# A change to a kernel

A Trainium2 kernel in raw Bass. Each change is traced through the code before it is run; then its result is given, and at the end why.

## The inputs

From the reference program:

~~~python
D_MODEL = 1024
BATCH = 1
SEQ = 256
DEPTH = 2
CHUNK = 64
MIX_WIDTH = D_MODEL
A_HEADS = 4
A_DK = 128
A_DV = 128
B_HEADS = 4
B_DK = 64
B_DV = 128
GLA_RANK = 16
GLA_TAU = 16.0
C_HEADS = 4
C_DK = 64
C_DV = 128
ROPE_BASE = 10000.0
D_WIDTH = 512
D_BLOCKS = 8
D_BLOCK_DIM = D_WIDTH // D_BLOCKS
D_CONV = 4
RGLRU_C = 8.0
MOE_GROUPS = 4
MOE_EXPERTS_PER_GROUP = 8
MOE_N_EXPERTS = MOE_GROUPS * MOE_EXPERTS_PER_GROUP
MOE_TOPK = 2
MOE_DFF = 512
N_EVEN = (DEPTH + 1) // 2
N_ODD = DEPTH // 2
EPS = 1e-6
EVEN_SPLITS = (A_HEADS * A_DK, A_HEADS * A_DK, A_HEADS * A_DV, A_HEADS * A_DV,
               B_HEADS * B_DK, B_HEADS * B_DK, B_HEADS * B_DV, GLA_RANK, B_HEADS * B_DV)
EVEN_IN = sum(EVEN_SPLITS)
ODD_SPLITS = (C_HEADS * C_DK, C_HEADS * C_DK, C_HEADS * C_DV, C_HEADS * C_DV, D_WIDTH, D_WIDTH)
ODD_IN = sum(ODD_SPLITS)
kernel_name = 'hybrid_hgrn2_gla_retnet_rglru_hmoe'
~~~

The reference program's inputs, by name, type and shape:

~~~text
x: float32 [1, 256, 1024]
norm_mix: float32 [2, 1024]
norm_ffn: float32 [2, 1024]
norm_final: float32 [1024]
even_w_in: float32 [1, 1024, 3600]
hgrn_lb_logits: float32 [3, 512]
hgrn_norm_w: float32 [1, 512]
gla_w_up: float32 [1, 16, 256]
gla_b_up: float32 [1, 256]
gla_norm_w: float32 [1, 512]
even_w_out: float32 [1, 1024, 1024]
odd_w_in: float32 [1, 1024, 2560]
ret_norm_w: float32 [1, 512]
conv_w: float32 [1, 4, 512]
conv_b: float32 [1, 512]
rglru_w_r: float32 [1, 8, 64, 64]
rglru_b_r: float32 [1, 512]
rglru_w_i: float32 [1, 8, 64, 64]
rglru_b_i: float32 [1, 512]
rglru_lambda: float32 [1, 512]
odd_w_out: float32 [1, 1024, 1024]
moe_w_group: float32 [2, 1024, 4]
moe_b_group: float32 [2, 4]
moe_w_expert: float32 [2, 1024, 32]
moe_b_expert: float32 [2, 32]
moe_w1: float32 [2, 32, 1024, 512]
moe_w3: float32 [2, 32, 1024, 512]
moe_w2: float32 [2, 32, 512, 1024]
~~~

## The kernel

This version passes the check below. Parts that the changes do not touch are left out, as marked.

~~~python
from contextlib import ExitStack
import numpy as np
import concourse.bass as bass
from concourse import mybir
F32 = mybir.dt.float32
F32R = mybir.dt.float32r
I32 = mybir.dt.int32
U8 = mybir.dt.uint8
BF16 = mybir.dt.bfloat16
ACT = mybir.ActivationFunctionType
ALU = mybir.AluOpType
AX = mybir.AxisListType
P = 128
T = 256
TT = T // P
D = 1024
KC = D // P
EPS = 1e-6
HEADS = 4
CONV = 4
RG_C = 8.0
NG, NE_G = 4, 8
NE = NG * NE_G
ROUTE = NG + NE
FF = 512
PASS = 32
Q = P // PASS
SLOTS = 3
SLOT = 3 * D * FF // P
PIECE = KC * 512
ORDER = (2, 0, 1)
HALF = PIECE // 2
# ... lines 33 to 39 stand in the diff
TURN_BANKS = (6, 7, 1, 3)
ROUTE_BANKS = ((0, 2, 4), (0, 1, 2))
X_BANK = 4
ROW_BANK = 7
LAG = 2
UNITS = ((1, 0), (1, PIECE), (1, 2 * PIECE), (0, 0))
STEPS = tuple([(n, u, h) for n, u in order for h in range(1 if n == "b_low" else 2)] for order in (
# ... lines 47 to 50 left out
def last_step(l, name):
    return max(i for i, step in enumerate(STEPS[l], 1) if step[0] == name)
# ... lines 53 to 63 left out
    at, out = 0, {}
# ... lines 65 to 68 left out
def shape_constants():
    p = np.arange(P)
    half = 32
# ... lines 72 to 93 left out
class Staged:
    def __init__(self, sem, each):
        self.sem, self.each = sem, each
    def at(self, stage, value):
        return self.sem, self.each * stage + value
def trunk(nc, x_in, even_w_in, even_w_out, odd_w_in, odd_w_out, gla_w_up, rglru_w_r, rglru_w_i,
# ... lines 100 to 103 left out
    assert n_lent <= PIECE
    vec_at, n_vec = places(VECTORS)
    with ExitStack() as ctx:
        def sb(name, shape, dt=F32):
            return ctx.enter_context(nc.sbuf_tensor(name, shape, dt))
        def sem(name):
            return ctx.enter_context(nc.semaphore(name))
        low_banks = ctx.enter_context(nc.psum_tensor("low_banks", [P, Q, 512], F32))
        sums_of_x = ctx.enter_context(nc.psum_tensor("sums_of_x", [P, Q, 512], F32))
        bank = [low_banks[:, q, :] for q in range(Q)] + [sums_of_x[:, q, :] for q in range(Q)]
        def x_half(h):
            return sums_of_x[:, 2 * h:2 * h + 2, :].rearrange("p q (a t) -> p a q t", a=TT)
        def chunk_in_bank(k):
# ... lines 117 to 130 stand in the diff
        root = sb("root", [P, 2])
        scale = sb("scale", [P, 2])
        scale_2 = sb("scale_2", [P, 2])
        lb_e = sb("lb_e", [P, 3, 4])
        lb_t = sb("lb_t", [P, 3, 4])
        head_ss = sb("head_ss", [P, 16])
        head_r = sb("head_r", [P, 16])
        head_m = sb("head_m", [P, 8])
        lent_from = -(-nc.sbuf_base // 32) * 32
        lent = sb("lent", [P, PIECE])
        w_rg = lent[:, lent_at["w_rg"][0]:lent_at["w_rg"][0] + 1024].rearrange("p (g m c) -> p g m c", g=2, m=4)
        sp = sb("sp", [P, 8, 4])
        counts = sb("counts", [1, NE], I32)
        zeros = sb("zeros", [P, T], BF16)
        spare = sb("spare", [P, 4])
        w_cols = sb("w_cols", [P, 2 * KC])
        def const(name, a=0, b=None):
            at, w = (kept_at if name in KEPT else lent_at)[name]
# ... lines 149 to 166 stand in the diff
            return vecs[:, at + a:at + (w if b is None else b)]
        ident = const("ident")
        rests = {unit: nc.alloc_sbuf_tensor_at(f"w_lo{unit}", [P, PIECE], F32R, offset=weights_at + 4 * (UNITS[unit][0] * SLOT + UNITS[unit][1]))
                 for unit in range(len(UNITS))}
        act_lo = nc.alloc_sbuf_tensor_at("act_lo", [P, KC, T], F32R, offset=act_at)
        y_lo = nc.alloc_sbuf_tensor_at("y_lo", [P, KC, T], F32R, offset=y_at)
        w_hi = nc.alloc_sbuf_tensor_at("w_hi", [P, 2, HALF], F32R, offset=weights_at + 4 * PIECE)
        act_hi = nc.alloc_sbuf_tensor_at("act_hi", [P, KC, T], F32R, offset=weights_at + 4 * 2 * PIECE)
        y_hi = nc.alloc_sbuf_tensor_at("y_hi", [P, KC, T], F32R, offset=weights_at + 4 * (2 * PIECE + HALF))
        def work(at, size):
            return weights[:, 2, at:at + size]
# ... lines 178 to 183 left out
        low, w_up = work(10752, T), work(11008, T)
        masks_wide = weights[:, 2, 11264:11264 + len(LEVELS) * P]
        restart, restart_B = decA[1], decB[1]
        def buffer_of(l, i):
            return 2 if STEPS[l][i - 1][1] is None else (i - (l == 0 and i > last_step(0, "b_low"))) % 2
        def step_parts(l, i):
            name, unit, half = STEPS[l][i - 1]
            slot, at = UNITS[unit]
            part = slice(half * HALF, (half + 1) * HALF)
# ... lines 193 to 207 left out
        def first_piece(l, k):
            _, raw_w, lo, hi = step_parts(l, 1 + k // 4)
            part = slice(k % 4 * 512, k % 4 * 512 + 512)
# ... lines 211 to 230 left out
        place = over("y_T", TT, NE)
# ... lines 232 to 236 left out
        silu = over("gates", P)
        hid = over("gates", P)
        hid_T = over("gates", Q, PASS)
        y_tok = over("gates", T)
        ident_loaded, vecs_loaded, route_w_loaded, w_up_loaded = map(sem, ("ident_loaded", "vecs_loaded", "route_w_loaded", "w_up_loaded"))
        w_picked, w_turned, w_cols_set = map(sem, ("w_picked", "w_turned", "w_cols_set"))
        consts_loaded, rg_loaded, final_w_loaded = map(sem, ("consts_loaded", "rg_loaded", "final_w_loaded"))
        x_loaded = [sem(f"x_loaded{a}") for a in range(TT)]
        half_loaded, piece_loaded = {}, {}
        for even, odd, parts in (("a_f", "d_x", 3), ("a_q", None, 2), ("even_out1", "odd_out0", 2)):
            for half in range(parts):
                both = sem(f"loaded_{even}_{odd}_part{half}")
# ... lines 249 to 256 left out
        hi_set, step_done = Staged(sem("hi_set"), len(STEPS[0])), Staged(sem("step_done"), len(STEPS[0]) - 1)
        lo_set = Staged(sem("lo_set"), len(STEPS[0]))
# ... lines 259 to 263 left out
        up_loaded = [sem(f"up_loaded_slot{s}") for s in range(SLOTS)]
        down_loaded = [sem(f"down_loaded_slot{s}") for s in range(SLOTS)]
        masks_loaded = sem("masks_loaded")
        pool_set, vector_step, scalar_step = map(sem, ("pool_set", "vector_step", "scalar_step"))
# ... lines 268 to 280 left out
        x_added = Staged(sem("x_added"), 4)
# ... lines 282 to 284 left out
        x_turned = Staged(sem("x_turned"), 4)
# ... lines 286 to 289 left out
        af_kept, sig_done, aq_kept, bqk_kept, low_kept = map(sem, ("af_kept", "sig_done", "aq_kept", "bqk_kept", "low_kept"))
        aq_scaled, bqk_scaled, dg_scaled = map(sem, ("aq_scaled", "bqk_scaled", "dg_scaled"))
        f_ready, f_logged, key_ready = map(sem, ("f_ready", "f_logged", "key_ready"))
        z_set, z_logged = map(sem, ("z_set", "z_logged"))
        lb_set, lb_exped = map(sem, ("lb_set", "lb_exped"))
        gap_ready_A, gap_exped_A, decayed_A = map(sem, ("gap_ready_A", "gap_exped_A", "decayed_A"))
        gap_ready_B, gap_exped_B, decayed_B = map(sem, ("gap_ready_B", "gap_exped_B", "decayed_B"))
        scores_ready_A, scores_kept_A, cross_kept_A = map(sem, ("scores_ready_A", "scores_kept_A", "cross_kept_A"))
        scores_ready_B, scores_kept_B, cross_kept_B = map(sem, ("scores_ready_B", "scores_kept_B", "cross_kept_B"))
        qk_kept, swapped, rotated = map(sem, ("qk_kept", "swapped", "rotated"))
        dx_kept, dg_kept, conv_done = map(sem, ("dx_kept", "dg_kept", "conv_done"))
        ret_ready, ret_kept, rg_ready, rg_gated = map(sem, ("ret_ready", "ret_kept", "rg_ready", "rg_gated"))
        a_done, th_root, lam_set, lam_exped = map(sem, ("a_done", "th_root", "lam_set", "lam_exped"))
        dg_squared, dg_inner, dg_tanh = map(sem, ("dg_squared", "dg_inner", "dg_tanh"))
# ... lines 304 to 325 left out
        gathered = sem("gathered")
        got_kept = sem("got_kept")
        got_turned = sem("got_turned")
        got_scaled = sem("got_scaled")
# ... lines 330 to 337 stand in the diff
        down_done = sem("down_done")
        y_kept = sem("y_kept")
        scattered = sem("scattered")
        weighed, final_scale, final_set_v = map(sem, ("weighed", "final_scale", "final_set_v"))
        out_stored = sem("out_stored")
# ... lines 343 to 356 stand in the diff
        def over_experts(eng, l, expert, counts_ready, apart=FOURTH + 1):
            if l == 0:
                pass_count[eng.engine] = eng.alloc_register(f"passes_{eng.engine.name}")
                eng.reg_mov(pass_count[eng.engine], 0)
            n = pass_count[eng.engine]
            counts_ready()
            def one(e, like, turn):
                tokens = eng.value_load(counts[0:1, bass.ds(e, 1)], min_val=0, max_val=T)
                def passes(body):
                    with eng.Fori(0, tokens, PASS) as base:
                        body(base, eng.snap(n, min_val=0, max_val=2 * NE * T // PASS))
                        eng.reg_add(n, n, 1)
                expert(e, like, turn, passes)
            for e in range(apart):
                one(e, e, 0)
            with eng.Fori(0, (NE - 1 - apart) // 3) as i:
                for s in range(3):
                    one(3 * i + (apart + s), apart + s, i)
            one(NE - 1, NE - 1, 0)
            return eng.snap(n, min_val=0, max_val=2 * NE * T // PASS)
        block = ctx.enter_context(nc.Block())
        @block.sync
        def _(sp_q):
            def x_tile(a):
                sp_q.dma_start(x[:, a, :], x_in[0, a * P:(a + 1) * P, :]).then_inc(x_loaded[a], 16)
            def piece(name, unit, w_in, cols, width=512):
                slot, at = (2, LOW_AT) if unit is None else UNITS[unit]
                dst = weights[:, slot, at:at + KC * width].rearrange("p (k c) -> p k c", k=KC)
                src = w_in[0, :, cols:cols + width].rearrange("(k p) c -> p k c", k=KC)
                if unit == 0 and name in SPLIT:
                    for half, (first, last) in enumerate(((0, 2), (2, 4), (4, KC))):
                        sp_q.dma_start(dst[:, first:last, :], src[:, first:last, :]).then_inc(half_loaded[name, half][0], 16)
                elif name in SPLIT:
                    for half in range(2):
                        part = slice(half * KC // 2, (half + 1) * KC // 2)
                        sp_q.dma_start(dst[:, part, :], src[:, part, :]).then_inc(half_loaded[name, half][0], 16)
                else:
                    sp_q.dma_start(dst, src).then_inc(piece_loaded[name][0], 16)
            def out_half(name, unit, w_out, first, half):
                slot, at = UNITS[unit]
                dst = weights[:, slot, at + half * HALF:at + (half + 1) * HALF].rearrange("p (k c) -> p k c", k=2)
                first += 2 * half
                src = w_out[0, first * P:(first + 2) * P, :].rearrange("(k p) c -> p k c", p=P)
                sp_q.dma_start(dst, src).then_inc(half_loaded[name, half][0], 16)
            def out_weights(name, unit, w_out, first):
                slot, at = UNITS[unit]
                dst = weights[:, slot, at:at + PIECE].rearrange("p (k c) -> p k c", k=4)
                src = w_out[0, first * P:(first + 4) * P, :].rearrange("(k p) c -> p k c", p=P)
                sp_q.dma_start(dst, src).then_inc(piece_loaded[name][0], 16)
            passes = sp_q.alloc_register("passes_SP")
            sp_q.reg_mov(passes, 0)
            def up_to(e):
                tokens = sp_q.value_load(counts[0:1, bass.ds(e, 1)], min_val=0, max_val=T)
                with sp_q.Fori(0, tokens, PASS):
                    sp_q.reg_add(passes, passes, 1)
                return sp_q.snap(passes, min_val=1, max_val=2 * NE * T // PASS)
            def load_w(l, e, src, place, loaded):
# ... lines 414 to 483 stand in the diff
            n_first = const_at["before"][0]
            n_lent = const_at["swap"][0]
            sp_q.dma_start(consts[:, 0:2 * P], shape_consts[:, 0:2 * P]).then_inc(ident_loaded, 16)
            sp_q.dma_start(lent[:, lent_at["row_of"][0]:lent_at["row_of"][0] + P + KC], shape_consts[:, 2 * P:n_first]
# ... lines 488 to 494 left out
            for j in range(Q):
# ... lines 496 to 500 left out
            sp_q.dma_start(consts[:, 2 * P:], shape_consts[:, n_first:n_lent]).then_inc(consts_loaded, 16)
            sp_q.wait_ge(*step_done.at(0, last_step(0, "a_f")))
            piece("b_v", 0, even_w_in, C["b_v"])
            sp_q.wait_ge(*step_done.at(0, last_step(0, "a_q")))
# ... lines 505 to 511 stand in the diff
            out_weights("even_out0", 0, even_w_out, 0)
            sp_q.wait_ge(*step_done.at(0, last_step(0, "a_g")))
            early_up(0)
# ... lines 515 to 532 stand in the diff
            early_up(1)
            sp_q.wait_ge(*step_done.at(1, last_step(1, "d_gate")))
            load_down(1, 2, ORDER[2])
# ... lines 536 to 545 stand in the diff
            load_experts(1)
            sp_q.wait_ge(final_set_v, 1)
            sp_q.dma_start(out[0, P:2 * P, :], tok[:, 1, :]).then_inc(out_stored, 16)
        @block.gpsimd
        def _(pool):
# ... lines 551 to 563 left out
            for g, w in enumerate((rglru_w_r, rglru_w_i)):
                for half in range(2):
                    pool.dma_start(w_rg[64 * half:64 * half + 64, g, :, 64 * half:64 * half + 64],
                                   w[0, half:8:2].rearrange("m d e -> d m e")).then_inc(rg_loaded, 16)
        @block.tensor
        def _(pe):
# ... lines 570 to 588 left out
            def first_channels(l):
                for k in range(KC):
# ... lines 591 to 597 left out
                    if k % 4 == 3:
                        ins.then_inc(step_done.sem, 1)
            def by_channel(l, i, banks, midway=None):
                _, _, lo, hi = step_parts(l, i)
                half = STEPS[l][i - 1][2]
# ... lines 603 to 610 left out
                ins.then_inc(step_done.sem, 1)
            def low_rank():
# ... lines 613 to 621 left out
                ins.then_inc(step_done.sem, 1)
            def by_token(l, i, banks, midway=None):
                _, _, lo, hi = step_parts(l, i)
                half = STEPS[l][i - 1][2]
                pe.wait_ge(*rest_is_set(l, i))
                for a, b in enumerate(banks):
                    if midway and a:
                        midway()
                    for j in range(4):
                        k, cols, rows = half * 4 + j, slice(j * 512, (j + 1) * 512), slice(a * P, (a + 1) * P)
                        ins = three(bank[b][:, :], act_hi[:, k, rows], act_lo[:, k, rows], hi[:, cols], lo[:, cols],
                                    k == 0, k == KC - 1)
                ins.then_inc(step_done.sem, 1)
# ... lines 635 to 656 left out
            def project_out(l, i, first=False, midway=None):
# ... lines 658 to 662 left out
                ins.then_inc(step_done.sem, 1)
            def finish_out(l, i):
# ... lines 665 to 668 left out
                def turn(t, js=range(4)):
                    a, h = GROUPS[t]
                    pe.wait_ge(*x_added.at(l, 2 * h + 2))
# ... lines 672 to 679 left out
                    if js[-1] == 3:
                        ins.then_inc(x_turned.sem, 1)
                def logits_of(g):
                    pe.wait_ge(*x_added.at(l, g + 1))
# ... lines 684 to 717 left out
            def even_mixer():
# ... lines 719 to 732 left out
                pe.wait_ge(w_up_loaded, 16 * Q)
# ... lines 734 to 744 left out
                def scores_A(i):
# ... lines 746 to 762 left out
                    else:
                        for a in range(TT):
                            for h in range(HEADS):
                                part, at = buf[:, h, a * P:(a + 1) * P], (a * HEADS + h) * 64
# ... lines 767 to 769 left out
                def scores_B(i):
# ... lines 771 to 782 left out
                    for a in tiles:
                        for m in range(2):
                            for parity in range(2):
                                rows = slice(64 * parity, 64 * parity + 64)
# ... lines 787 to 832 left out
                project_out(0, 16, first=True, midway=lambda: pe.wait_ge(*proj_kept.at(0, 8)))
# ... lines 834 to 839 left out
            def odd_mixer():
# ... lines 841 to 877 left out
                for b, (s0, t0) in enumerate(((0, 0), (P, P), (0, P))):
                    for m in range(2):
                        for parity in range(2):
                            rows = slice(64 * parity, 64 * parity + 64)
# ... lines 882 to 893 left out
                for a in range(TT):
                    for h in range(HEADS):
                        blocks = [(0, 0)] if a == 0 else [(2, 0), (1, 1)]
                        for j, (b, src) in enumerate(blocks):
                            ins = pe.matmul(bank[2 + a][:, h * P:(h + 1) * P], SCv[:, h % 2, b, h // 2, :],
                                            tok[:, src, h * P:(h + 1) * P], start=(j == 0), stop=(j == len(blocks) - 1))
# ... lines 900 to 902 left out
                project_out(1, 11, first=True)
# ... lines 904 to 907 left out
                project_out(1, 12, midway=turn_retention)
                pe.wait_ge(*y_rest.at(1, 8))
                project_out(1, 13)
                finish_out(1, 14)
# ... lines 912 to 918 stand in the diff
                    begin_sums(4)
                pe.wait_ge(*chosen_set.at(l, 1))
                pe.wait_ge(consts_loaded, 16)
                pe.matmul(bank[0][:, 0:NE], const("before"), chosen[:, 0, :], start=True, stop=True)
                pe.matmul(bank[0][:, NE:2 * NE], const("before"), chosen[:, 1, :], start=True, stop=False)
                pe.matmul(bank[0][:, NE:2 * NE], const("ones"), chosen[:, 0, :], start=False, stop=True)
                pe.matmul(bank[0][:, 64:64 + NE], const("ones"), chosen[:, 0, :], start=True, stop=False)
                pe.matmul(bank[0][:, 64:64 + NE], const("ones"), chosen[:, 1, :], start=False, stop=True).then_inc(ranks_ready.sem, 1)
# ... lines 927 to 933 stand in the diff
                        pe.wait_ge(*mean_set.at(3, 1))
                        keep_warm(4, 2)
                    pe.wait_ge(*x_kept.at(l, 4))
                    pe.wait_ge(*routed.at(l, 2))
                def expert(e, like, turn, passes):
                    last, slot = like == NE - 1, ORDER[like % 3]
# ... lines 940 to 946 stand in the diff
                            for q in range(Q):
                                ins = pe.matmul(bank[0][PASS * q:PASS * (q + 1), 0:T], pick[:, a, :], tok[:, a, q * T:(q + 1) * T],
                                                start=(a == 0), stop=(a == TT - 1), tile_position=(0, PASS * q), skip_group_check=True)
                        ins.then_inc(gathered, 1)
                        pe.wait_ge(spread_set, 2 * n + 2)
                        for a in range(TT):
                            ins = pe.transpose(bank[3][:, T + a * P:T + (a + 1) * P], spread[:, a, :], ident)
                        ins.then_inc(spread_turned, 1)
                        pe.wait_ge(got_kept, n + 1)
                        for s in range(2):
                            ins = pe.transpose(bank[1][:, s * P:(s + 1) * P], got[:, s * P:(s + 1) * P], ident)
                        ins.then_inc(got_turned, 1)
                        pe.wait_ge(got_scaled, n + 1)
                        if last:
# ... lines 961 to 974 stand in the diff
                                                tile_position=(0, PASS * j), skip_group_check=True)
                            if k == KC // 2 - 1:
                                ins.then_inc(up_half_done, 1)
                        ins.then_inc(up_done, 1)
                        pe.wait_ge(spread_kept, n + 1)
                        pe.wait_ge(hid_turned, n + 1)
                        if last:
                            pe.wait_ge(*down_begun.at(l, 16))
                        else:
                            pe.wait_ge(down_loaded[slot], all_down)
                        for c in range(Q):
                            if last and c == Q // 2:
                                pe.wait_ge(down_loaded[slot], all_down)
                            for q in range(Q):
                                ins = pe.matmul(bank[3][PASS * q:PASS * (q + 1), T:2 * T], hid_T[:, c, :],
                                                down[:, c, q * T:(q + 1) * T], start=(c == 0), stop=(c == Q - 1),
                                                tile_position=(0, PASS * q), skip_group_check=True)
                        ins.then_inc(down_done, 1)
                        pe.wait_ge(y_kept, n + 1)
                        for j in range(TT):
                            for q in range(Q):
                                rows = slice(PASS * q, PASS * (q + 1))
                                dst, part = bank[X_BANK + q][:, j * T:(j + 1) * T], slice(j * P, (j + 1) * P)
                                if l == 0:
                                    ins = pe.matmul(dst, y_tok[rows, part], spread_T[rows, :], start=False, stop=True,
                                                    tile_position=(PASS * q, 0), skip_group_check=True)
                                else:
                                    ins = pe.matmul(dst, spread_T[rows, part], y_tok[rows, :], start=False, stop=True,
# ... lines 1003 to 1009 stand in the diff
            turn_tokens()
            keep_warm(4, 3)
            even_mixer()
            route(0)
# ... lines 1014 to 1018 left out
        def _(act):
# ... lines 1020 to 1024 left out
            def f(out_, in_, fn, **kw):
                return act.activation(out_, in_, fn, **kw)
# ... lines 1027 to 1041 left out
            def chunk_hi(l, k):
# ... lines 1043 to 1045 left out
                f(act_hi[:, k, :], chunk_in_bank(k), ACT.Copy, scale=w_cols[:, KC * l + k:KC * l + k + 1]).then_inc(scaled_a.sem, 1)
# ... lines 1047 to 1051 left out
            def finish_mix(l):
                for g in range(4):
                    act.wait_ge(*x_added.at(l, g + 1))
                    chunks = slice(2 * g, 2 * g + (2 if g < 3 else 1))
                    f(squares[:, chunks, :], act_T[:, chunks, :], ACT.Square).then_inc(squared.sem, 1)
                norm_root(2 * l + 1)
                act.activation(spare[:, 1:2], zeros[:, 0:1], ACT.Exp)
            def keep_tokens(l, h):
                for a in range(TT):
                    t = 2 * h + a
                    act.wait_ge(*x_turned.at(l, t + 1 if l == 0 else 2 * h + 2))
# ... lines 1063 to 1073 left out
            def round_step(l, i):
                name, raw_w, _, hi = step_parts(l, i)
                act.wait_ge(*is_loaded(half_loaded[name, STEPS[l][i - 1][2]] if name in SPLIT else piece_loaded[name]))
                before = [j for j in range(1, i) if buffer_of(l, j) == buffer_of(l, i)]
                if before:
                    act.wait_ge(*step_done.at(l, before[-1]))
                act.copy(hi, raw_w).then_inc(hi_set.sem, splits_of(l, i))
            def even_mixer():
# ... lines 1082 to 1087 left out
                act.wait_ge(*step_done.at(0, 4))
# ... lines 1089 to 1091 left out
                def exp_level(i, buf, b_run, ready, done):
# ... lines 1093 to 1095 left out
                    if h == P:
                        first, scale_first = v[:, :, 0:h], 1.0
                        second = b_run.rearrange("p (n c) -> p n c", c=2 * h)[:, :, h:]
                    else:
                        first, scale_first, second = v[:, :, 0:h], -1.0, v[:, :, h:]
                    f(v[:, :, h:], second, ACT.Exp).then_inc(done, 1)
                    f(v[:, :, 0:h], first, ACT.Exp, scale=scale_first).then_inc(done, 1)
# ... lines 1103 to 1106 left out
                def keep(g):
                    act.wait_ge(*step_done.at(0, 9 + 2 * g))
# ... lines 1109 to 1118 left out
                act.wait_ge(*step_done.at(0, 7))
# ... lines 1120 to 1131 left out
                f(gates[:, :, 0:512], gates[:, :, 0:512], ACT.Silu).then_inc(gates_open, 1)
# ... lines 1133 to 1148 left out
                for j, (dst, src) in enumerate(((SB[:, 512:768], bank[6][:, 0:256]), (SB[:, 1280:1536], bank[7][:, 0:256]))):
                    act.wait_ge(scores_ready_B, 2 * (len(LEVELS) + 1) + j + 1)
                    act.copy(dst, src).then_inc(cross_kept_B, 1)
                round_step(0, 16)
                act.wait_ge(*step_done.at(0, 15))
                for a in range(TT):
                    f(gates[:, a, 512:1024], bank[4 + a][:, :], ACT.Silu, scale=scale[:, a:a + 1]).then_inc(proj_kept.sem, 1)
# ... lines 1156 to 1163 left out
            def odd_mixer():
                act.wait_ge(*step_done.at(1, 2))
# ... lines 1166 to 1170 left out
                act.wait_ge(*step_done.at(1, 4))
# ... lines 1172 to 1190 left out
                act.wait_ge(*step_done.at(1, 6))
# ... lines 1192 to 1199 left out
                act.wait_ge(*step_done.at(1, 8))
# ... lines 1201 to 1211 left out
                for a in range(TT):
                    f(gates[:, a, 0:512], bank[a][:, :], ACT.Silu, scale=scale[:, a:a + 1]).then_inc(proj_kept.sem, 1)
# ... lines 1214 to 1223 left out
            def experts(l):
                def expert(e, like, turn, passes):
                    def body(base, n):
                        act.wait_ge(gathered, n + 1)
                        act.copy(got[:, :], bank[0][:, 0:T]).then_inc(got_kept, 1)
# ... lines 1229 to 1235 stand in the diff
                return over_experts(act, l, expert, lambda: act.wait_ge(*routed.at(l, 2)))
            square_tokens()
            first_hi_of(0, (0, 1))
            norm_root(0)
            first_hi_of(0, (2, 3))
# ... lines 1241 to 1244 left out
            for b in range(Q):
# ... lines 1246 to 1273 left out
            for h in range(2):
                if h:
                    act.wait_ge(weighed, 1)
                for a in range(TT):
                    f(tok[:, a, h * 512:(h + 1) * 512].rearrange("p (q t) -> p q t", q=2), x_half(h)[:, a], ACT.Square,
                      scale=D ** -0.5, accum_out=head_ss[:, 2 * h + a:2 * h + a + 1]).then_inc(squared.sem, 1)
# ... lines 1280 to 1286 left out
        def _(dve):
# ... lines 1288 to 1295 left out
            def norm_mean(s):
                dve.wait_ge(*squared.at(s, 4))
                ts(sums[:, :], sums[:, :], 1.0 / D, EPS, ALU.mult, ALU.add).then_inc(mean_set.sem, 1)
# ... lines 1299 to 1337 left out
            def token_scale(l):
# ... lines 1339 to 1341 left out
                for a in range(TT):
                    ts(sumsq[:, a * P:(a + 1) * P], ident, scale[:, a:a + 1], None, ALU.mult).then_inc(row_scaled.sem, 1)
# ... lines 1344 to 1348 left out
            def tokens_mean(s, b):
                dve.wait_ge(*sums_ready.at(s - 1, 1))
                ts(sums[:, :], bank[b][:, 0:TT], 1.0 / D, EPS, ALU.mult, ALU.add).then_inc(mean_set.sem, 1)
# ... lines 1352 to 1364 left out
            def finish_mix(l):
                def add(g):
                    dve.wait_ge(*mix_ready.at(l, g + 1))
                    tt(pair_of(act_T, g), pair_of(x_T, g), pair_in_bank(OUT_BANKS[l][g]), ALU.add).then_inc(x_added.sem, 1)
# ... lines 1369 to 1376 left out
                dve.wait_ge(*x_added.at(l, 4))
# ... lines 1378 to 1419 left out
            def even_mixer():
# ... lines 1421 to 1423 left out
                dve.wait_ge(*step_done.at(0, 2))
# ... lines 1425 to 1449 left out
                def decay(i, buf, k_, q_, exped, done):
# ... lines 1451 to 1453 left out
                    tt(v[:, :, h:], v[:, :, h:], qv[:, :, h:], ALU.mult).then_inc(done, 1)
                    tt(v[:, :, 0:h], v[:, :, 0:h], kv[:, :, 0:h], ALU.mult).then_inc(done, 1)
# ... lines 1456 to 1465 left out
                def keep(i, dst, src, kept):
                    if i == 0:
                        tt(dst.rearrange("p (n t) -> p n t", t=P), src[:, 0:512].rearrange("p (n t) -> p n t", t=P),
                           ident.unsqueeze(1).to_broadcast([P, 4, P]), ALU.mult).then_inc(kept, 1)
# ... lines 1470 to 1473 left out
                    dve.copy_predicated(dst.rearrange("p (n b c) -> p n b c", n=n, c=2 * h)[:, :, :, h:],
                                        mask.unsqueeze(1).to_broadcast([P, n, nb, h]),
                                        src[:, 0:n * 64].rearrange("p (n b c) -> p n b c", n=n, c=h)).then_inc(kept, 1)
# ... lines 1477 to 1497 left out
                dve.wait_ge(*step_done.at(0, 5))
                tt(low, bank[0][:, 0:T], row, ALU.mult).then_inc(low_kept, 1)
# ... lines 1500 to 1542 left out
                def mean_heads(grp):
# ... lines 1544 to 1549 left out
                    part = by_group(head_ss, grp)
                    ts(part, part, 1.0 / P, EPS, ALU.mult, ALU.add).then_inc(heads_mean.sem, 1)
                def norm_heads(grp):
                    dve.wait_ge(*heads_root.at(0, grp + 1))
                    part = by_group(head_r, grp)
# ... lines 1555 to 1575 left out
            def odd_mixer():
# ... lines 1577 to 1627 left out
                for m in range(4):
                    part = slice(m * T, (m + 1) * T)
# ... lines 1630 to 1679 left out
            def route(l):
# ... lines 1681 to 1711 left out
                tt(below, lm, r_tops[:, :, 0:1].to_broadcast([P, TT, NE]), ALU.subtract).then_inc(top_gap.sem, 1)
                dve.wait_ge(vector_step, steps[0])
                tt(chosen[:, :, :], r_left[:, :, 0:NE], lm, ALU.not_equal).then_inc(chosen_set.sem, 1)
# ... lines 1715 to 1724 left out
                dve.tensor_copy(counts[0:1, :], bank[0][0:1, 64:64 + NE]).then_inc(routed.sem, 1)
                stt(place[:, :, :], bank[0][:, 0:2 * NE].rearrange("p (a e) -> p a e", a=TT), 1.0, chosen[:, :, :],
                    ALU.add, ALU.mult).then_inc(routed.sem, 1)
            def experts(l, w):
                def expert(e, like, turn, passes):
                    def body(base, n):
                        numbers = const("iota")[:, bass.ds(base.with_bounds(max_val=T - PASS), PASS)]
                        for a in range(TT):
                            ts(pick[:, a, :], numbers, place[:, a, bass.ds(e, 1)], scale[:, a:a + 1],
                               ALU.is_equal, ALU.mult).then_inc(picked, 1)
                        for a in range(TT):
                            ts(spread[:, a, :].rearrange("p (q s) -> p q s", q=Q), numbers.unsqueeze(1).to_broadcast([P, Q, PASS]),
                               place[:, a, bass.ds(e, 1)], gate[:, a, bass.ds(e, 1)], ALU.is_equal, ALU.mult).then_inc(spread_set, 1)
                        dve.wait_ge(got_turned, n + 1)
                        tt(got_T[:, :, :, :], bank[1][:, 0:T].rearrange("p (s q t) -> p s q t", s=2, q=Q),
# ... lines 1740 to 1747 stand in the diff
                total = over_experts(dve, l, expert, lambda: dve.wait_ge(*routed.at(l, 2)))
                dve.wait_ge(scattered, total)
            norm_columns()
            split_first(0)
            rest_step(0, 3)
# ... lines 1753 to 1814 left out
~~~

## The check

Each version is built for the chip and then run in the instruction-level simulator with its race detector on. The run must end, and the outputs must be finite and agree with the reference within bounds. A version can fail by a data race, a semaphore race, a deadlock, NaN or inf, wrong values, a read of memory that it has not written, or a refusal by the build. The simulator fills memory that was never written with NaN and refuses most reads of bytes that still belong to an earlier tile. The race detector takes semaphore waits and drains, with what follows from them, as order. Queue order serves between TensorE's matmuls and transposes, except in the row-tile case below; on another engine it does not order a compute instruction's write after an earlier compute instruction's read, whatever the distance. It also counts as data races, when nothing orders them, two engines on one PSUM bank and 32-partition quadrant, reads included; two matmuls from different row tiles of one tiling mode into one bank and quadrant; and two Pool instructions in which different Q7 cores both read or both write the same 16 partitions, the cores being counted from each operand's start partition. A wait on an engine's compute instruction covers its earlier compute instructions. Most reads of SBUF or PSUM bytes last written under another tensor's name are refused, padding included.

## Change 1, to the kernel above

~~~diff
--- before.py
+++ after.py
@@ -33,7 +33,6 @@
 LOW_AT = 7680
 LOW = 32
 FOURTH = 3
-STEADY = 7
 LEVELS = (64, 32, 16, 8, 4, 2, 1)
 GROUPS = ((0, 0), (1, 0), (0, 1), (1, 1))
 OUT_BANKS = ((0, 2, 4, 5), (4, 5, 6, 7))
@@ -117,14 +116,16 @@
             return bank[X_BANK + k // 2][:, k % 2 * T:k % 2 * T + T]
         weights_at = -(-nc.sbuf_base // 32) * 32
         weights = sb("weights", [P, SLOTS, SLOT])
+        x_at = -(-nc.sbuf_base // 32) * 32
+        x = sb("x", [P, TT, D])
         act_at = -(-nc.sbuf_base // 32) * 32
         act_T = sb("act_T", [P, KC, T])
+        assert act_at - x_at == 4 * HALF
         y_at = -(-nc.sbuf_base // 32) * 32
         y_T = sb("y_T", [P, KC, T])
         consts = sb("consts", [P, n_kept])
         vecs = sb("vecs", [P, n_vec])
         masks = sb("masks", [P, len(LEVELS) * P], U8)
-        x = sb("x", [P, TT, D])
         tok = sb("tok", [P, TT, D])
         gates = sb("gates", [P, TT, D])
         sums = sb("sums", [P, 2])
@@ -149,18 +150,18 @@
             return (consts if name in KEPT else lent)[:, at + a:at + (w if b is None else b)]
         up_pairs = nc.alloc_sbuf_tensor_at("up_pairs", [P, (lent_from - weights_at) // 4 + PIECE], F32, offset=weights_at)
         lent_place = (lent_from - weights_at) // 4
+        x_place = (x_at - weights_at) // 4
+        def up_slot(e):
+            return ORDER[(e - (e > FOURTH)) % 3]
         def w1_place(e):
-            return ORDER[e % 3] * SLOT
+            return x_place if e == FOURTH else up_slot(e) * SLOT
         def w3_place(e):
-            return lent_place if e == FOURTH else ORDER[(e - (e > FOURTH)) % 3] * SLOT + PIECE
+            return lent_place if e == FOURTH else up_slot(e) * SLOT + PIECE
         def at_place(at):
             return up_pairs[:, at:at + PIECE]
-        def up_swapped(e):
-            return w3_place(e) < w1_place(e)
         def up_view(e):
-            low, high = sorted((w1_place(e), w3_place(e)))
-            first = at_place(low)
-            return bass.AP(first.tensor, first.offset, [first.ap[0], [512, KC], [high - low, 2], [1, 512]])
+            first = at_place(w1_place(e))
+            return bass.AP(first.tensor, first.offset, [first.ap[0], [512, KC], [w3_place(e) - w1_place(e), 2], [1, 512]])
         final_w = y_T[:, KC // 2:, :].rearrange("p k t -> p (k t)")
         def vec(name, a=0, b=None):
             at, w = vec_at[name]
@@ -330,8 +331,8 @@
         spread_turned = sem("spread_turned")
         spread_kept = sem("spread_kept")
         up_done, up_half_done = sem("up_done"), sem("up_half_done")
-        fourth_begun = Staged(sem("fourth_begun"), 16)
-        early_w3 = [sem(f"early_w3_{i}") for i in range(2)]
+        fourth_up = Staged(sem("fourth_up"), 48)
+        sums_begun = sem("sums_begun")
         silu_done = sem("silu_done")
         hid_ready = sem("hid_ready")
         hid_turned = sem("hid_turned")
@@ -343,14 +344,14 @@
         up_begun, down_begun = Staged(sem("up_begun"), 32), Staged(sem("down_begun"), 16)
         def up_count(l, e):
             def of(e):
-                return 16 if FOURTH <= e < STEADY else 32
+                return 64 if e in (1, FOURTH + 1) else 32
+            same = [j for j in range(NE) if j != FOURTH and up_slot(j) == up_slot(e)]
+            return l * sum(map(of, same)) + sum(of(j) for j in same if j <= e)
+        def down_count(l, e):
+            def of(e):
+                return 32 if e == 1 else 16
             same = [j for j in range(NE) if j % 3 == e % 3]
             return l * sum(map(of, same)) + sum(of(j) for j in same if j <= e)
-        def down_count(l, e):
-            same = [j for j in range(NE) if j % 3 == e % 3]
-            return 16 * (l * len(same) + same.index(e) + 1)
-        def w3_early(l, e):
-            return early_w3[e % 2], 32 * l + 16 * ((e - FOURTH) // 2 + 1)
         def by_group(heads, grp):
             return heads[:, :].rearrange("p (a g h) -> p a g h", a=TT, g=2)[:, :, grp, :]
         pass_count = {}
@@ -414,70 +415,83 @@
                 sp_q.dma_start(at_place(place), src[l, bass.ds(e, 1)].rearrange("o (p k) f -> p (o k f)", k=KC)
                                ).then_inc(loaded, 16)
             def load_up(l, e, like):
-                load_w(l, e, moe_w1, w1_place(like), up_loaded[ORDER[like % 3]])
-                load_w(l, e, moe_w3, w3_place(like), up_loaded[ORDER[like % 3]])
-            def load_w3_early(l, e):
-                load_w(l, e, moe_w3, w3_place(e), w3_early(l, e)[0])
+                load_w(l, e, moe_w1, w1_place(like), up_loaded[up_slot(like)])
+                load_w(l, e, moe_w3, w3_place(like), up_loaded[up_slot(like)])
+            def load_half(l, e, src, place, half, loaded):
+                rows = "(p c) d -> p (c d)" if src is moe_w2 else "(p k) f -> p (k f)"
+                part = slice(half * HALF, (half + 1) * HALF)
+                sp_q.dma_start(at_place(place)[:, part], src[l, e].rearrange(rows, p=P)[:, part]).then_inc(loaded, 16)
+            def fourth_w3(l):
+                load_w(l, FOURTH, moe_w3, w3_place(FOURTH), fourth_up.sem)
             def load_down(l, e, slot):
                 sp_q.dma_start(weights[:, slot, 2 * PIECE:], moe_w2[l, bass.ds(e, 1)].rearrange("o (p c) d -> p (o c d)", c=Q)
                                ).then_inc(down_loaded[slot], 16)
             def early_up(l):
                 load_w(l, 2, moe_w3, w3_place(2), up_loaded[ORDER[2]])
+            def second_down(l, half):
+                load_half(l, 1, moe_w2, ORDER[1] * SLOT + 2 * PIECE, half, down_loaded[ORDER[1]])
+            def second_up(l, w1_half, w3_half):
+                load_half(l, 1, moe_w1, w1_place(1), w1_half, up_loaded[up_slot(1)])
+                load_half(l, 1, moe_w3, w3_place(1), w3_half, up_loaded[up_slot(1)])
             def first_experts(l):
                 load_up(l, 0, 0)
                 load_down(l, 0, ORDER[0])
                 sp_q.wait_ge(*step_done.at(l, last_step(l, ("even_out0", "odd_out1")[l])))
-                load_w(l, 2, moe_w1, w1_place(2), up_loaded[ORDER[2]])
+                load_w(l, 2, moe_w1, w1_place(2), up_loaded[up_slot(2)])
                 if l:
                     sp_q.dma_start(final_w, norm_final.rearrange("(o d) -> o d", o=1).to_broadcast([P, D])).then_inc(final_w_loaded, 16)
+                final = len(STEPS[l])
+                sp_q.wait_ge(*step_done.at(l, final - 1))
+                second_up(l, 0, 1 - buffer_of(l, final))
                 sp_q.wait_ge(*mix_ready.at(l, 4))
-                load_up(l, 1, 1)
-                load_down(l, 1, ORDER[1])
-            def take_over(l, e, like, before):
-                sp_q.wait_ge(up_done, before)
-                load_up(l, e, like)
-                sp_q.wait_ge(down_done, before)
-                load_down(l, e, ORDER[like % 3])
-            def fourth_expert(l, before):
-                w1, place, slot = moe_w1[l, FOURTH].rearrange("(p k) f -> p (k f)", k=KC), at_place(w1_place(FOURTH)), ORDER[FOURTH % 3]
-                sp_q.wait_ge(up_half_done, before)
-                sp_q.dma_start(place[:, 0:HALF], w1[:, 0:HALF]).then_inc(fourth_begun.sem, 16)
-                sp_q.wait_ge(up_done, before)
-                sp_q.dma_start(place[:, HALF:], w1[:, HALF:]).then_inc(up_loaded[slot], 16)
-                load_w3_early(l, FOURTH + 1)
-                sp_q.wait_ge(down_done, before)
-                load_down(l, FOURTH, slot)
+                second_up(l, 1, buffer_of(l, final))
+                second_down(l, 1)
+                sp_q.wait_ge(*x_added.at(l, 4))
+                load_half(l, FOURTH, moe_w1, x_place, 0, fourth_up.sem)
+                sp_q.wait_ge(*((sums_begun, 1) if l == 0 else x_turned.at(1, 4)))
+                load_half(l, FOURTH, moe_w1, x_place, 1, fourth_up.sem)
+            def fifth_up(l, half):
+                load_half(l, FOURTH + 1, moe_w1, w1_place(FOURTH + 1), half, up_loaded[up_slot(FOURTH + 1)])
+                load_half(l, FOURTH + 1, moe_w3, w3_place(FOURTH + 1), half, up_loaded[up_slot(FOURTH + 1)])
             def load_experts(l):
                 sp_q.wait_ge(*routed.at(l, 2))
-                fourth_expert(l, up_to(0))
-                for e in range(FOURTH + 1, STEADY):
-                    before = up_to(e - 3)
-                    sp_q.wait_ge(up_done, before)
-                    load_w(l, e, moe_w1, w1_place(e), up_loaded[ORDER[e % 3]])
-                    if e + 1 < STEADY:
-                        sp_q.wait_ge(*w3_early(l, e - 1))
-                        load_w3_early(l, e + 1)
-                    sp_q.wait_ge(down_done, before)
-                    load_down(l, e, ORDER[e % 3])
-                with sp_q.Fori(0, (NE - 1 - STEADY) // 3) as i:
-                    for s in range(3):
-                        take_over(l, 3 * i + (STEADY + s), STEADY + s, up_to(3 * i + (STEADY + s - 3)))
+                done = up_to(0)
+                sp_q.wait_ge(up_half_done, done)
+                fifth_up(l, 0)
+                sp_q.wait_ge(up_done, done)
+                fifth_up(l, 1)
+                sp_q.wait_ge(down_done, done)
+                load_down(l, FOURTH, ORDER[0])
+                for e in (1, 2):
+                    done = up_to(e)
+                    sp_q.wait_ge(up_done, done)
+                    load_up(l, e + 4, e + 4)
+                    sp_q.wait_ge(down_done, done)
+                    load_down(l, e + 3, ORDER[e])
+                done = up_to(FOURTH)
+                sp_q.wait_ge(down_done, done)
+                load_down(l, 2 * FOURTH, ORDER[0])
+                with sp_q.Fori(0, (NE - 2 - 2 * FOURTH) // 3) as i:
+                    for j in range(3):
+                        e, like = 3 * i + (2 * FOURTH + 1 + j), 2 * FOURTH + 1 + j
+                        done = up_to(3 * i + (FOURTH + 1 + j))
+                        sp_q.wait_ge(up_done, done)
+                        load_up(l, e, like)
+                        sp_q.wait_ge(down_done, done)
+                        load_down(l, e, ORDER[like % 3])
                 last_expert(l, NE - 1, up_to(NE - 4))
-            def last_expert(l, e, before):
+            def last_expert(l, e, done):
+                slot = up_slot(e)
+                sp_q.wait_ge(up_loaded[slot], up_count(l, e - 3))
+                sp_q.wait_ge(up_done, done)
+                for half, loaded in enumerate((up_begun.sem, up_loaded[slot])):
+                    load_half(l, e, moe_w1, w1_place(e), half, loaded)
+                    load_half(l, e, moe_w3, w3_place(e), half, loaded)
                 slot = ORDER[e % 3]
-                sp_q.wait_ge(up_loaded[slot], up_count(l, e - 3))
-                sp_q.wait_ge(up_done, before)
-                for half, loaded in enumerate((up_begun.sem, up_loaded[slot])):
-                    part = slice(half * HALF, (half + 1) * HALF)
-                    for place, src in ((w1_place(e), moe_w1), (w3_place(e), moe_w3)):
-                        sp_q.dma_start(at_place(place)[:, part], src[l, e].rearrange("(p k) f -> p (k f)", k=KC)[:, part]
-                                       ).then_inc(loaded, 16)
                 sp_q.wait_ge(down_loaded[slot], down_count(l, e - 3))
-                sp_q.wait_ge(down_done, before)
+                sp_q.wait_ge(down_done, done)
                 for half, loaded in enumerate((down_begun.sem, down_loaded[slot])):
-                    part = slice(half * HALF, (half + 1) * HALF)
-                    sp_q.dma_start(weights[:, slot, 2 * PIECE:][:, part], moe_w2[l, e].rearrange("(p c) d -> p (c d)", c=Q)[:, part]
-                                   ).then_inc(loaded, 16)
+                    load_half(l, e, moe_w2, slot * SLOT + 2 * PIECE, half, loaded)
             C = EVEN_COLS
             n_small = vec_at["w_route"][0]
             x_tile(0)
@@ -505,7 +519,7 @@
             piece("a_g", 1, even_w_in, C["a_g"])
             sp_q.wait_ge(*step_done.at(0, last_step(0, "b_qk")))
             load_down(0, 2, ORDER[2])
-            load_w3_early(0, FOURTH)
+            fourth_w3(0)
             sp_q.wait_ge(*step_done.at(0, last_step(0, "a_i")))
             piece("b_r", 3, even_w_in, C["b_r"])
             sp_q.wait_ge(*step_done.at(0, last_step(0, "b_v")))
@@ -515,18 +529,19 @@
             for half in range(2):
                 sp_q.wait_ge(*step_done.at(0, last_step(0, "b_r") - 1 + half))
                 out_half("even_out1", 3, even_w_out, 4, half)
+            second_down(0, 0)
             sp_q.wait_ge(*heads_mean.at(0, 2))
             first_experts(0)
             load_experts(0)
             C = ODD_COLS
-            sp_q.wait_ge(down_done, up_to(NE - 3))
+            up_to(NE - 3)
+            sp_q.wait_ge(up_done, up_to(NE - 2))
             piece("d_x", 0, odd_w_in, C["d_x"])
-            sp_q.wait_ge(up_done, up_to(NE - 2))
             piece("c_qk", 1, odd_w_in, C["c_qk"])
             piece("d_gate", 2, odd_w_in, C["d_gate"])
             sp_q.dma_start(lent[:, 0:lent_at["w_rg"][0]], shape_consts[:, n_lent:]).then_inc(consts_loaded, 16)
-            sp_q.wait_ge(down_done, up_to(NE - 1))
             piece("c_g", 3, odd_w_in, C["c_g"])
+            up_to(NE - 1)
             sp_q.wait_ge(*step_done.at(1, last_step(1, "d_x")))
             piece("c_v", 0, odd_w_in, C["c_v"])
             sp_q.wait_ge(*step_done.at(1, last_step(1, "c_qk")))
@@ -536,10 +551,11 @@
             sp_q.wait_ge(*step_done.at(1, last_step(1, "c_v")))
             out_weights("odd_out1", 0, odd_w_out, 4)
             sp_q.wait_ge(ret_kept, 4)
-            load_w3_early(1, FOURTH)
+            fourth_w3(1)
             for half in range(2):
                 sp_q.wait_ge(*step_done.at(1, last_step(1, "c_g") - 1 + half))
                 out_half("odd_out0", 3, odd_w_out, 0, half)
+            second_down(1, 0)
             sp_q.wait_ge(*heads_mean.at(1, 1))
             sp_q.wait_ge(*y_rest.at(1, 4))
             first_experts(1)
@@ -912,7 +928,8 @@
             def route(l):
                 def begin_sums(b):
                     for k in (2 * (b - X_BANK), 2 * (b - X_BANK) + 1):
-                        pe.matmul(chunk_in_bank(k), ident, act_T[:, k, :], start=(k % 2 == 0), stop=True, skip_group_check=True)
+                        ins = pe.matmul(chunk_in_bank(k), ident, act_T[:, k, :], start=(k % 2 == 0), stop=True, skip_group_check=True)
+                    return ins
                 if l == 0:
                     begin_sums(5)
                     pe.wait_ge(*mean_set.at(1, 1))
@@ -927,7 +944,7 @@
                 if l == 0:
                     pe.wait_ge(*x_kept.at(0, 2))
                     begin_sums(6)
-                    begin_sums(7)
+                    begin_sums(7).then_inc(sums_begun, 1)
             def experts(l):
                 def start():
                     if l == 1:
@@ -940,7 +957,6 @@
                     up = up_view(like)
                     down = weights[:, slot, 2 * PIECE:].rearrange("p (c d) -> p c d", c=Q)
                     all_up, all_down = up_count(l, like) + 32 * turn, down_count(l, like) + 16 * turn
-                    halved = last or like == FOURTH
                     def body(base, n):
                         pe.wait_ge(picked, 2 * n + 2)
                         for a in range(TT):
@@ -961,14 +977,12 @@
                             keep_warm(8, 0)
                             pe.wait_ge(*up_begun.at(l, 32))
                         elif like == FOURTH:
-                            pe.wait_ge(*fourth_begun.at(l, 16))
+                            pe.wait_ge(*fourth_up.at(l, 48))
                         else:
-                            pe.wait_ge(up_loaded[slot], all_up)
-                        if FOURTH <= like < STEADY and like == e:
-                            pe.wait_ge(*w3_early(l, e))
+                            pe.wait_ge(up_loaded[up_slot(like)], all_up)
                         for k in range(KC):
-                            if halved and k == KC // 2:
-                                pe.wait_ge(up_loaded[slot], all_up)
+                            if last and k == KC // 2:
+                                pe.wait_ge(up_loaded[up_slot(like)], all_up)
                             for j in range(Q):
                                 ins = pe.matmul(bank[2][PASS * j:PASS * (j + 1), 0:T], got_T[:, k % 2, k // 2, :],
                                                 up[:, k, :, j * P:(j + 1) * P], start=(k == 0), stop=(k == KC - 1),
@@ -1003,7 +1017,7 @@
                                                     tile_position=(PASS * q, 0), skip_group_check=True)
                         ins.then_inc(scattered, 1)
                     passes(body)
-                over_experts(pe, l, expert, start, apart=STEADY)
+                over_experts(pe, l, expert, start)
             pe.wait_ge(pool_set, 2)
             keep_warm(10, 0)
             pe.wait_ge(ident_loaded, 32)
@@ -1229,7 +1243,7 @@
                         act.wait_ge(spread_turned, n + 1)
                         act.copy(spread_T[:, :], bank[3][:, T:2 * T]).then_inc(spread_kept, 1)
                         act.wait_ge(up_done, n + 1)
-                        f(silu[:, :], bank[2][:, P * up_swapped(like):P * up_swapped(like) + P], ACT.Silu).then_inc(silu_done, 1)
+                        f(silu[:, :], bank[2][:, 0:P], ACT.Silu).then_inc(silu_done, 1)
                         act.wait_ge(down_done, n + 1)
                         act.copy(y_tok[:, :], bank[3][:, T:2 * T]).then_inc(y_kept, 1)
                     passes(body)
@@ -1740,8 +1754,7 @@
                            w.rearrange("p (q s) -> p s q", s=2).unsqueeze(3).to_broadcast([P, 2, Q, PASS]),
                            ALU.mult).then_inc(got_scaled, 1)
                         dve.wait_ge(silu_done, n + 1)
-                        w3_at = P * (not up_swapped(like))
-                        tt(hid[:, :], silu[:, :], bank[2][:, w3_at:w3_at + P], ALU.mult).then_inc(hid_ready, 1)
+                        tt(hid[:, :], silu[:, :], bank[2][:, P:2 * P], ALU.mult).then_inc(hid_ready, 1)
                         dve.wait_ge(hid_ready, n + 1)
                         dve.transpose(hid_T[:, :, :], hid[:, :].rearrange("p (f c) -> p c f", c=Q)).then_inc(hid_turned, 1)
                     passes(body)
~~~

### Trace

1. The diff in order.
 - `STEADY` goes.
 - `x` moves from after `masks` to between `weights` and `act_T`, with an assert that it is 4*HALF bytes.
 - `up_slot` is new. `w1_place(3)` becomes `x_place`, `w3_place(3)` stays the lent area, and other experts use `ORDER[(e-(e>3))%3]`.
 - `up_view` no longer sorts; its pair step is `w3_place - w1_place`.
 - `fourth_up` (48 per layer) and `sums_begun` replace `fourth_begun` and `early_w3`.
 - `up_count` and `down_count` are rewritten.
 - The sync queue's loads are rewritten.
 - The layer-1 weight waits change.
 - `begin_sums` returns its instruction.
 - The PE waits change, `apart` takes its default 4, and the silu and hid offsets are fixed.

2. Sizes. `SLOT = 3*1024*512/128 = 12288` words, `PIECE = 4096`, `HALF = 2048`. `x` is TT*D = 2048 words, 8192 bytes, which equals 4*HALF, so the assert holds. `x_place` is 3*12288 = 36864 if nothing pads. w1 of expert 3 covers 36864..40959: `x` (2048 words) and then `act_T` (KC*T = 2048 words). `y_T` begins at 40960 and is untouched. `up_pairs` spans from the weights to the end of lent, so the view covers it. Total space does not change.

3. `up_view` steps. For e=0, w1 is 2*SLOT and w3 is +PIECE, so the step is 4096. For e=3 the step is lent - x_place, positive because `lent` lies after `x`. `lent_from` follows `y_T`, consts, vecs, masks, tok and gates, so the step passes 2048+2048+2048 words. The Trainium skill states that the step field is 16 bits, and that 32768 fails. The earlier version's step was lent_place - ORDER[0]*SLOT = lent_place - 24576, which is 12288 larger, so the new step is smaller. All steps are positive, and the view starts at w1, so w1 always falls in columns 0:P, and the silu and hid offsets 0:P and P:2P agree.

4. Slots. `up_slot`: e=0→2, 1→0, 2→1, 3→2 in name only, 4→ORDER[0]=2, 5→0, 6→1, 7→2, 31→ORDER[30%3]=2. Down slots are ORDER[e%3]: 3→2, 4→0, 5→1, 6→2, 31→ORDER[1]=0. Loop classes: `one(3i+(4+s), 4+s, i)` with (NE-1-4... ) needs `apart`. The default is FOURTH+1 = 4, and (31-4)//3 = 9 trips, so 4..30. Expert 31 is last. like 4,5,6 have up slots 2,0,1 and down slots 0,1,2; a stride of 3 keeps both.

5. Up counts. Slot 2 of up holds 0,4,7,...,31: e=0 gives 32, e=4 64 (four halves), each later one 32. PE at turn i waits all_up = up_count(l,4)+32*i = 96+32i, and e=7 (turn 1) gives 128 = 32+64+32. Slot 0 holds 1,5,8..: 1 gives four halves, 64; 5 gives 96. Slot 1 holds 2,6,..: two loads, 32. Expert 31 puts 32 on `up_begun` and 32 on `up_loaded[2]`, so `of`=32 matches. Layer 1's base is the sum over `same`, which excludes FOURTH. The counts agree.

6. Down counts. Slot ORDER[1]=0: e=1 two halves, 32; e=4 16. For the last expert, 31%3=1: halves go 16 to `down_begun` and 16 to `down_loaded[0]`, so `of`=16. The layer-1 base follows.

7. Is `down_count(l,like)+16*turn` right where a class begins? like 4 at turn 0: 32+16 = 48. like 6, slot 2: experts 0,3,6 give 48. These match the loads: expert 0, 3 and 6 (2*FOURTH=6) each one load into slot ORDER[0]. The loop in `load_experts` loads e = 3i+7+j for (32-2-6)//3 = 8 trips, so 7..30. Up loads: 4 (fifth_up), 5, 6 (e+4 for e=1,2), 7..30, 31. Down loads: 3, 4, 5 (e+3), 6, 7..30, 31. All are covered.

8. Reuse of up slots. Expert 4's up goes in slot 2 after expert 0's `up_half_done` and `up_done`. 5 and 6 wait for 1 and 2. 7 waits `up_to(3i+4)`, which is expert 4: same slot. 31 waits NE-4=28, same slot 2. In the down case 7's down slot is ORDER[1]=0, previous user 4; 8 has 5; 6 has 3 through `up_to(FOURTH)`. Expert 31 down follows 28. `up_to` is called for 0,1,2,3,4..27,28 in order, one each; then NE-3=29, 30 and 31 after. The register thus accumulates every expert once: the bare `up_to(NE-3)` and `up_to(NE-1)` keep the count.

9. Could fifth_up(0) overwrite rows still read? The half covers words 0..2047 of each piece, k 0..3, and `up_half_done` comes after k=3. In the multi-pass case `done` is the total number of passes, so it is the last pass's half.

10. `last_expert`: `up_count(l, 28)` with slot up_slot(31)=2 holds 0,4,...,28, so the wait is on the right semaphore. Does PE's `up_begun` and then `up_loaded[up_slot]` at all_up hold? Turn is 0 and up_count(31) counts all. Yes.

11. Expert 3's w1 into `x` and `act_T`. Half 0 takes `x` after `x_added.at(l,4)`. Who reads `x` then? The name `x` in layer 0 is read by the token turning (early) and by squares; the transposes of x feed `x_T`, used by `add(g)`: `tt(pair_of(act_T, g), pair_of(x_T, g), ...)`. `x_T`'s definition is left out. The DMA waits on DVE's `x_added`, which covers earlier DVE instructions, and the earlier readers of `x` on PE and ACT precede them by data dependence. In layer 1 nothing printed reads `x` by that name: `keep_tokens` writes tok. Final stores use `tok`.

12. Half 1 takes `act_T`. In layer 0, `begin_sums` 4..7 on PE read act_T, and `sums_begun` is on the last matmul of the last. Readers also include ACT `f(squares.., act_T..)` in `finish_mix`, and PE `turn`. ACT squares precede `mean_set.at(1,1)`, on which PE waits before the next part of `route`; PE also waits `x_kept.at(0,2)`, ACT after its squares. `squares` for the eighth chunk is done elsewhere, before the same mean. So layer 0 is ordered. Chunk 0,1 (`begin_sums(4)`) is PE, earlier or in lines left out.

13. In layer 1 the wait is `x_turned.at(1,4)`. `start()` has `if l == 1:` with left-out text, whose hunk shows `begin_sums(4)` in `route`'s left-out body and layer 1 printing `keep_warm`. In layer 1 the residual stays token-major: scatter uses `bank[X_BANK+q][:, j*T...]` with `spread_T` as the stationary side, so the sums start from transposes by `turn`, which carry `x_turned`. ACT squares of act_T are a second reader: do they finish before `x_turned` 4?

14. PE's `turn` waits only `x_added`, as printed, and ACT's squares wait `x_added` too. The load of half 1 waits `x_turned.at(1,4)`, a PE increment. In layer 1, does PE wait on ACT's `squared` before the last turn? Turn 4 is `GROUPS[3]=(1,1)`, and lines 672-679 and 684-717 are left out. In `first_experts`, before the half 1 wait, the queue waits only step_done, mix_ready and x_added. The `logits_of(g)` matmuls are also on PE and read act_T or a scaled copy; a PE logits matmul issued after the last turn would read act_T too. Both orders sit in left-out lines: the ones that interleave turns, logits and sums of squares. Turns of four groups normally pad the wait for the sums, and PE's column sums read `squares`, after ACT's `squared`. The printed lines do not settle it.

15. Other readers of `act_T`: `act_lo`, `act_hi` are at `act_at` and in the weights. `act_lo` is allocated at `act_at`, over act_T, as PE operand in the projections: all over by `mix_ready`. A read refusal could come from names: `at_place` reads `up_pairs`, written by DMA under that name, at x, act_T, weights and lent. Layer 1 rewrites `act_lo` or `act_T` (DVE) before reading; the expert-3 reads on PE finish before `scattered` totals. Layer 1's x is fed by the sums, not by `x`. Fine.

16. Layer 1 weights. `d_x` (unit 0, slot 1 from UNITS (1,0)), c_qk and d_gate go to slot 1 after `up_done` of `up_to(30)`; c_g (unit 3) goes to slot 0, offset 0. UNITS 0,1,2 = slot 1 at 0, PIECE, 2*PIECE. Slot 1 up was last used by up_slot 30: ORDER[29%3]=ORDER[2]=1, so expert 30's up; the wait covers it. d_gate covers slot 1's down, last used by ORDER[e%3]=1, e=29; up_done of expert 30 follows expert 29's PE down matmuls in program order, and PE completes in order as the Trainium skill states. c_g in slot 0: up pieces last used by e=29 (ORDER[28%3]=0); also ordered. Expert 31 uses slot 2 up and slot 0 down (offset 2*PIECE), untouched by c_g. The reload of consts into lent only needs expert 3.

17. Early loads. `second_down(l,0)` writes slot ORDER[1]=0 at 2*PIECE, the first half: in names, `y_hi` is at 2*PIECE+HALF and `act_hi` at 2*PIECE with KC*T=2048 words, both offset from `weights_at`, slot 0. So the first half of expert 1's down lies on `act_hi`, free once the last `by_*` projection (b_r; c_g) has read it: the loop waits `last_step(b_r)`. Output projections read `y_hi`, the second half, loaded only after `mix_ready.at(l,4)`. Slot 0's `w_hi` at PIECE holds two buffers: w3_place(1)=PIECE, half `1 - buffer_of(final)` after step final-1, other half after mix_ready. w1 half 0 is unit 3 half 0, words 0..2047 of slot 0. `out_half(even_out1, 3)` has steps 16.. with halves; the last step 17 uses half 1 if its step order is half 0 then half 1. In layer 1 odd_out0 is steps before odd_out1 or after: `first_experts` waits `last_step` of odd_out1 before step final-1, so odd_out0 is last, consistent. ACT's rounding of the final step reads raw half 1 and writes its own buffer, untouched.

18. Is the lo rest (`w_lo3`, in place on unit 3) a problem for half 0? It is read by step final-1, done. For layer 1, step numbering is per layer and `final = len(STEPS[l])`; step_done's each is `len(STEPS[0])-1`, but `at(l, final-1)` adds it the usual way. Layer 0's final step may increment via `mix_ready` only, so final-1 is the last countable value and is reached.

19. Weighing. The counts, slot reuse, register order and the overlaid areas close. The riskiest new access is the DMA into `act_T`, layer 1's closed by `x_turned.at(1,4)` only if left-out PE lines put the other readers before it; layer 0's by `sums_begun`. No printed line yields a certain fault, so a pass is forecast, with a data race on `act_T` as the next likeliest.

Verdict before the run: it passes the check (chance of passing: 66 in 100).

### Result

The version read memory that it had not written, or went out of bounds.

~~~text
RuntimeError: Attempt to read data for sbuf tensor weights (id: 6) accessed memory that's potentially conflicting with
  - up_pairs_49 (line 151, 
~~~

## Trying a fix

The message refuses a read made through `weights` (id 6), because `up_pairs_49`, the view of line 151, conflicts there; the text is cut, with no address or engine. The change's `load_half` writes everything through `at_place`, hence `up_pairs`, including `moe_w2`. But PE reads the down matrix as `down = weights[:, slot, 2 * PIECE:]`. Expert 0's came through `load_down` under `weights`; expert 1's two halves come through `second_down`, at words 8192..12287 of slot 0, so its first down matmul likely raises this. Step 15 checked names only for the up operands. `last_expert` carries the same slip for expert 31, where the older code wrote `weights`. The writer has to use the reader's name: choosing it inside `load_half` mends both callers, while changing `down` would break every `load_down`.

~~~diff
--- before.py
+++ after.py
@@ -421,5 +421,6 @@
                 rows = "(p c) d -> p (c d)" if src is moe_w2 else "(p k) f -> p (k f)"
                 part = slice(half * HALF, (half + 1) * HALF)
-                sp_q.dma_start(at_place(place)[:, part], src[l, e].rearrange(rows, p=P)[:, part]).then_inc(loaded, 16)
+                dst = weights[:, place // SLOT, 2 * PIECE:] if src is moe_w2 else at_place(place)
+                sp_q.dma_start(dst[:, part], src[l, e].rearrange(rows, p=P)[:, part]).then_inc(loaded, 16)
             def fourth_w3(l):
                 load_w(l, FOURTH, moe_w3, w3_place(FOURTH), fourth_up.sem)
~~~

Both `moe_w2` callers pass `slot * SLOT + 2 * PIECE`, and 8192 is below 12288, so `place // SLOT` gives the slot and the bytes stay the same. Writer and reader then share the name; the up halves keep `up_pairs`, which `up_view` reads. Counts, waits and space are unchanged. The refusal could have hidden a later fault: the left-out readers of `x` and `act_T`, above all layer 1's squares against the half 1 load, remain the main risk. Chance of passing: 77 in 100.

The patched version passed the check.

The pass confirms that the name in the DMA's destination was at fault, for expert 1 and expert 31 together; which read raised the message was not isolated. The patch gives up nothing and adds no order: it only quiets the check, as the same bytes move under the same waits (not run on a chip). The forecast counts layer 1's squares as left out, but `f(squares[:, chunks, :], act_T[:, chunks, :], ACT.Square)` is printed, for seven of the eight chunks.

## Why change 1 failed

The check's rule decides: "Most reads of SBUF or PSUM bytes last written under another tensor's name are refused". Before the change `load_down` and the halved loads of `last_expert` wrote w2 through `weights`, the name PE reads. The addresses agree, since `up_pairs` starts at `weights_at`; by them, PE would have fetched the intended w2 under its waits on `down_loaded[slot]` and `down_begun`, so for this failure only the checker objects.

The trace in hindsight. Step 15 raised the right rule but applied it only to the up pieces. Step 17 followed `second_down` into slot 0 by address, found the bytes free, and did not compare the writer's name with the reader's. Two printed lines side by side would have shown the clash: `load_half` ends in `at_place(place)[:, part]`, and the unchanged PE line is `down = weights[:, slot, 2 * PIECE:]`.

Steps 13 and 14 left `act_T` in layer 1 open; the patched version keeps that load and wait, and showed no race. Step 13 also calls the text of `start()` and the body of `route` left out; both are printed between the kernel and the diff, and `begin_sums(4)` stands under `if l == 0:`, so it belongs to layer 0 only. Step 17 miscounts layer 0's last step as 17: of the ten names that the printed lines give for that layer, nine have two steps each, and `b_low` has one, so the last is 19 and `project_out(0, 16, first=True)` begins the four steps of the output. The code takes `len(STEPS[l])`, so no wait depends on the slip.

To carry over. Where allocations overlap, compare for each read, padding included, the tensor name in its operand with the name under which those bytes were last written, by a DMA or by an engine; equal addresses do not satisfy this checker.
